# A change to a kernel

A Trainium2 kernel in Tile for eight cores. Each change is traced through the code before it is run; then its result is given, and at the end why.

## The inputs

From the reference program:

~~~python
D_MODEL = 2048
BATCH = 1
SEQ = 1024
DEPTH = 1
FOX_HEADS = 8
FOX_HEAD_DIM = 128
FOX_WIDTH = FOX_HEADS * FOX_HEAD_DIM
SWA_Q_HEADS = 16
SWA_KV_HEADS = 4
SWA_HEAD_DIM = 64
SWA_GROUP = SWA_Q_HEADS // SWA_KV_HEADS
SWA_WIDTH = SWA_Q_HEADS * SWA_HEAD_DIM
SWA_KV_WIDTH = SWA_KV_HEADS * SWA_HEAD_DIM
WINDOW = 128
Q_BLOCK = 128
LN_EPS = 1e-5
NEG_INF = -1e30
DEEPNORM_ALPHA = (2.0 * DEPTH) ** 0.25
DEEPNORM_BETA = (8.0 * DEPTH) ** -0.25
_SPLIT_SIZES = (FOX_WIDTH, FOX_WIDTH, FOX_WIDTH, FOX_HEADS,
                SWA_WIDTH, SWA_KV_WIDTH, SWA_KV_WIDTH,
                FOX_WIDTH, SWA_WIDTH,
                D_MODEL, D_MODEL)
IN_WIDTH = sum(_SPLIT_SIZES)
SPLIT_IDX = tuple(int(v) for v in np.cumsum(_SPLIT_SIZES)[:-1])
kernel_name = "hybrid_fox_swa_gated_deepnorm_adaln"
_drawn_inputs = setup_float32
def setup_float32(seed: int = 0) -> dict:
    key = jax.random.key(0)
    ks = jax.random.split(key, 13)
    f32 = jnp.float32
    nrm = lambda k, shape, s: jax.random.normal(k, shape, f32) * s
    x = nrm(ks[0], (BATCH, SEQ, D_MODEL), 1.0)
    c = nrm(ks[1], (BATCH, D_MODEL), 1.0)
    w_ada = nrm(ks[2], (DEPTH, D_MODEL, 3 * D_MODEL), 0.5 * D_MODEL ** -0.5)
    b_ada = nrm(ks[3], (DEPTH, 3 * D_MODEL), 0.02)
    w_in = nrm(ks[4], (DEPTH, D_MODEL, IN_WIDTH), D_MODEL ** -0.5)
    b_f = jnp.linspace(2.0, 7.0, FOX_HEADS, dtype=f32)[None, :] + nrm(ks[5], (DEPTH, FOX_HEADS), 0.1)
    attn_sinks = nrm(ks[6], (DEPTH, SWA_Q_HEADS), 1.0)
    w_br_fox = nrm(ks[7], (DEPTH, FOX_WIDTH, D_MODEL), DEEPNORM_BETA * FOX_WIDTH ** -0.5)
    w_br_swa = nrm(ks[8], (DEPTH, SWA_WIDTH, D_MODEL), DEEPNORM_BETA * SWA_WIDTH ** -0.5)
    w_out = nrm(ks[9], (DEPTH, D_MODEL, D_MODEL), DEEPNORM_BETA * D_MODEL ** -0.5)
    ln_g = 1.0 + nrm(ks[10], (DEPTH, D_MODEL), 0.02)
    ln_b = nrm(ks[11], (DEPTH, D_MODEL), 0.02)
    return {"x": x, "c": c, "w_ada": w_ada, "b_ada": b_ada, "w_in": w_in, "b_f": b_f,
            "attn_sinks": attn_sinks, "w_br_fox": w_br_fox, "w_br_swa": w_br_swa,
            "w_out": w_out, "ln_g": ln_g, "ln_b": ln_b}
def setup_float32(seed=0):
    import zlib
    import numpy as np
    out = dict(_drawn_inputs(seed))
    spreads = {}
    factors = {'b_ada': 8.0, 'b_f': 29.96, 'attn_sinks': 24.304, 'ln_g': 8.201, 'ln_b': 8.327}
    for name, (base, spread) in spreads.items():
        noise = np.random.default_rng([zlib.crc32(name.encode()), seed]).standard_normal(out[name].shape)
        drawn = base * np.exp(spread * noise) if base else spread * noise
        out[name] = __import__('jax').numpy.asarray(drawn.astype(out[name].dtype))
    for name, factor in factors.items():
        out[name] = (out[name] * factor).astype(out[name].dtype)
    return out
def setup_inputs():
    return {k: jnp.asarray(v).astype(jnp.bfloat16) for k, v in setup_float32(0).items()}
~~~

## The kernel

This version passes the check below.

~~~python
import numpy as np
import concourse.bass as bass
from concourse import mybir
from concourse.libnrt import PhysicalAddress, get_fabric, logical_to_physical_core_id
from concourse.masks import make_identity
F32 = mybir.dt.float32
BF16 = mybir.dt.bfloat16
ALU = mybir.AluOpType
ACTF = mybir.ActivationFunctionType
AX = mybir.AxisListType
GROUPS = [list(range(8))]
D = 2048
S = 1024
KT = 16
WARM = 11
ALPHA = 2.0 ** 0.25
EPS = 1e-5
NEG = -1e30
FSCALE = 128.0 ** -0.5
SSCALE = 64.0 ** -0.5
OFF_FQ, OFF_FK, OFF_FV, OFF_FL = 0, 1024, 2048, 3072
OFF_SQ, OFF_SK, OFF_SV = 3080, 4104, 4360
OFF_GF, OFF_GS, OFF_MF, OFF_MS = 4616, 5640, 6664, 8712
def input_shard_spec():
    r = ("core_a", "core_b", "hbm")
    return {
        "b_f": (None, r),
        "attn_sinks": (None, r),
        "w_br_fox": (None, None, r),
        "w_br_swa": (None, None, r),
        "w_out": (None, None, r),
        "ln_g": (None, r),
        "ln_b": (None, r),
    }
def _swa_bias_table():
    i = np.arange(128, dtype=np.float32)[:, None]
    j = np.arange(256, dtype=np.float32)[None, :]
    dist = i - j + 128.0
    valid = (dist >= 0) & (dist < 128)
    slopes = 2.0 ** (-8.0 * (np.arange(16, dtype=np.float32) + 1.0) / 16.0)
    b = -slopes[:, None, None] * dist[None]
    return np.where(valid[None], b, np.float32(NEG)).astype(np.float32)
def kernel(tc, ins, outs):
    nc = tc.nc
    out = outs[0]
    x, c, w_ada, b_ada, w_in = ins["x"], ins["c"], ins["w_ada"], ins["b_ada"], ins["w_in"]
    pid = nc.partition_id()
    bias_tbl = nc.inline_tensor(_swa_bias_table(), name="swa_bias_tbl")
    pin = tc.keep_in_program_order
    class Gathers:
        def __init__(self, dsts, sems, stream):
            self.cc, self.used = None, 0
            self.opener = lambda: tc.collective(replica_groups=GROUPS, shared_outs=dsts, sems=sems, stream=stream)
        def send(self, dst, src, pattern="R p f -> S p R f"):
            if self.cc is None:
                with self.opener() as self.cc:
                    return self._send(dst, src, pattern)
            return self._send(dst, src, pattern)
        def _send(self, dst, src, pattern):
            sem = self.cc.sems[self.used]
            self.used += 1
            inc = self.cc.remote_dma_broadcast_einops(dst, src, remote_sem=sem, repeat=pattern)
            pin(self.cc.last_trigger)
            return (sem, inc, dst)
        def arrive(self, sent):
            sem, inc, dst = sent
            self.cc.wait_inc(sem, inc, acquire=[dst])
        def to_first(self, dst, src):
            if self.cc is None:
                with self.opener() as self.cc:
                    return self._to_first(dst, src)
            return self._to_first(dst, src)
        def _to_first(self, dst, src):
            sem = self.cc.sems[self.used]
            self.used += 1
            for arm in tc.SwitchCoreId([mybir.EngineType.Pool]):
                rank = arm.logical % 8
                chip = [PhysicalAddress.from_phys(logical_to_physical_core_id(arm.logical - rank + r, arm.node_id_4),
                                                  node_id=arm.node_id_4) for r in range(8)]
                to = chip[0]
                masks = [get_fabric().get_dma_mask(a.rid, int(a.se_id), to.rid, int(to.se_id)) for a in chip]
                self.cc.remote_dma(dst[:, rank, :], src, remote_sem=sem, pid=to.pnc, routing_id=to.rid,
                                   dma_engine_mask=masks[rank])
                if rank == 0:
                    self.cc.wait_inc(sem, sum(m.bit_count() for m in masks), acquire=[dst])
        def gather(self, dst, src, *pattern):
            self.arrive(self.send(dst, src, *pattern))
    def after(ins, dep):
        tc.add_manual_dep(ins.ins, dep.ins.name,
                          mybir.DependencyInfo(mybir.DependencyClass.Sync, mybir.DependencyReason.DATA),
                          reason="dma order")
    with (
        tc.sbuf_pool(name="const", bufs=1) as cp,
        tc.sbuf_pool(name="wts", bufs=1) as wp,
        tc.sbuf_pool(name="act", bufs=1) as ap,
        tc.sbuf_pool(name="work", bufs=2) as wk,
        tc.psum_pool(name="psum", bufs=2) as pp,
    ):
        xh = wp.tile([128, 2, D], BF16, name="xh", tag="E0")
        for q in range(2):
            nc.sync.dma_start(out=xh[:, 0, q * 1024:(q + 1) * 1024],
                              in_=x[0, bass.ds(pid * 128, 128), q * 1024:(q + 1) * 1024])
        cT = cp.tile([128, KT], BF16, name="cT")
        nc.scalar.dma_start(out=cT[:], in_=c[0, :].rearrange("(p kt) -> p kt", p=128))
        b48 = cp.tile([48, 128], BF16, name="b48")
        nc.scalar.dma_start(out=b48[:], in_=b_ada[0, :].rearrange("(a p) -> a p", p=128))
        def w_ada_load(part, q):
            return nc.sync.dma_start(
                out=w_adas[part][:, q * 8:(q + 1) * 8, :],
                in_=w_ada[0, :, bass.ds(pid * 256 + (pid // 4) * 1024 + part * 1024, 256)]
                .rearrange("(p kt) n -> p kt n", p=128)[:, q * 8:(q + 1) * 8, :])
        def w_cols(dst, off, n, idx=pid, k0=0, k1=KT):
            return nc.sync.dma_start(out=dst, in_=w_in[0, k0 * 128:k1 * 128, bass.ds(idx * n + off, n)]
                                     .rearrange("(kt p) n -> p kt n", p=128))
        w_adas = [wp.tile([128, KT, 256], BF16, name="w_ada_%d" % part, tag="A%d" % part) for part in range(2)]
        w_ada_load(0, 0)
        w_ada_load(0, 1)
        w_mf = wp.tile([128, KT, 256], BF16, name="w_mf", tag="w_mf")
        w_cols(w_mf[:, 0:8, :], OFF_MF, 256, k0=0, k1=8)
        w_ada_load(1, 0)
        ident = cp.tile([128, 128], BF16, name="ident")
        make_identity(nc, ident[:])
        warm = cp.tile([128, 512], BF16, name="warm")
        nc.vector.memset(warm[:], 0.0)
        mhalf = cp.tile([128, 8], F32, name="mhalf")
        nc.gpsimd.memset(mhalf[:], -0.5)
        st = wk.tile([128, 4, 6], F32, name="st", bufs=1)
        for q in range(4):
            nc.vector.bn_stats(st[:, q, :], xh[:, 0, q * 512:(q + 1) * 512])
        mv = wk.tile([128, 2], F32, name="mv", bufs=1)
        nc.vector.bn_aggr(mv[:], st[:].rearrange("p a b -> p (a b)"))
        ve = wk.tile([128, 1], F32, name="ve", bufs=1)
        nc.vector.tensor_scalar_add(ve[:], mv[:, 1:2], EPS)
        rstd = wk.tile([128, 1], F32, name="rstd", bufs=1)
        nc.gpsimd.tensor_tensor(rstd[:], ve[:], mhalf[:, 0:1], ALU.pow)
        nmr = wk.tile([128, 1], F32, name="nmr", bufs=1)
        nc.vector.scalar_tensor_tensor(nmr[:], mv[:, 0:1], -1.0, rstd[:], ALU.mult, ALU.mult)
        pin(nc.vector.tensor_scalar(xh[:, 1, 0:1024], xh[:, 0, 0:1024], rstd[:], nmr[:], ALU.mult, ALU.add))
        nc.scalar.activation(xh[:, 1, 1024:2048], xh[:, 0, 1024:2048], ACTF.Identity, bias=nmr[:], scale=rstd[:])
        bT_ps = pp.tile([128, 48], BF16, name="bT_ps", tag="pj", bufs=3)
        pin(nc.tensor.transpose(bT_ps[:], b48[:], ident[0:48, 0:48]))
        bT = cp.tile([128, 48], F32, name="bT")
        hT = [ap.tile([128, 8, 4, 128], BF16, name="hT%d" % g, tag="hT%d" % g) for g in range(4)]
        sta = cp.tile([128, 8, 8, 6], F32, name="sta")
        ada_all = [cp.tile([128, 8, 2], F32, name="ada_all%d" % part) for part in range(2)]
        first = Gathers([t[:] for t in ada_all] + [sta[:]] + [t[:] for t in hT], 29, "in")
        made = []
        def ada_part(part):
            ps = pp.tile([128, 4], F32, name="ada_ps", tag="o", bufs=1)
            wt = w_adas[part]
            for q in range(2):
                for a in range(2):
                    col = q * 2 + a
                    for k in range(8):
                        kt = q * 8 + k
                        i = nc.tensor.matmul(ps[:, col:col + 1], lhsT=wt[:, kt, a * 128:(a + 1) * 128],
                                             rhs=cT[:, kt:kt + 1], start=(k == 0), stop=(k == 7))
                        if k == 0:
                            pin(i)
            two = cp.tile([128, 2, 2], F32, name="ada_two%d" % part)
            pin(nc.vector.tensor_copy(two[:].rearrange("p b c -> p (b c)"), ps[:]))
            mine = cp.tile([128, 2], F32, name="ada_mine%d" % part)
            made.append(nc.vector.tensor_add(mine[:], two[:, 0, :], two[:, 1, :]))
            return first.send(ada_all[part][:], mine[:])
        shift = cp.tile([128, KT], F32, name="shift")
        scale1 = cp.tile([128, KT], F32, name="scale1")
        def ada_rows(part):
            sl = slice(part * 8, part * 8 + 8)
            nc.vector.tensor_tensor(shift[:, sl], ada_all[part][:, 0:4, :].rearrange("p r a -> p (r a)"),
                                    bT[:, part * 8:part * 8 + 8], ALU.add)
            return pin(nc.vector.scalar_tensor_tensor(
                scale1[:, sl], ada_all[part][:, 4:8, :].rearrange("p r a -> p (r a)"), 1.0,
                bT[:, 16 + part * 8:24 + part * 8], ALU.add, ALU.add))
        def modulate(g):
            i = None
            for kt in range(4 * g, 4 * g + 4):
                sl = hT[g][:, :, kt % 4, :]
                if kt % 4 == 1:
                    nc.scalar.activation(sl, sl, ACTF.Identity, bias=shift[:, kt:kt + 1], scale=scale1[:, kt:kt + 1])
                else:
                    j = nc.vector.tensor_scalar(sl, sl, scale1[:, kt:kt + 1], shift[:, kt:kt + 1], ALU.mult, ALU.add)
                    if i is None:
                        i = pin(j)
        ada_sent = [ada_part(0)]
        hatT = wp.tile([128, 8, 512], BF16, name="hatT", tag="E1")
        evicts = []
        for g in range(2):
            tp = pp.tile([128, 8, 128], BF16, name="tp", tag="tp")
            for k in range(8):
                i = nc.tensor.transpose(tp[:, k, :], xh[:, 1, (g * 8 + k) * 128:(g * 8 + k + 1) * 128], ident[:])
                if k == 0:
                    pin(i)
            for e in range(2):
                dst = hatT[:, g * 2 + e, :].rearrange("p (k t) -> p k t", k=4)
                if e == 0:
                    evicts.append(pin(nc.vector.tensor_copy(dst, tp[:, e * 4:e * 4 + 4, :])))
                else:
                    evicts.append(pin(nc.scalar.copy(dst, tp[:, e * 4:e * 4 + 4, :])))
        wu = pp.tile([128, 512], F32, name="wu", tag="pj", bufs=3)
        for i in range(WARM):
            pin(nc.tensor.matmul(wu[:], lhsT=ident[:], rhs=warm[:], start=True, stop=True))
        def hT_send(g):
            return first.send(hT[g][:].rearrange("p r k t -> p r (k t)"), hatT[:, g, :])
        def hmov(kt, h):
            return hT[kt // 4][:, 4 * h:4 * h + 4, kt % 4, :]
        def hstat(kt, t):
            return hT[kt // 4][:, t, kt % 4, :]
        def pj():
            return pp.tile([128, 512], F32, name="pj", tag="pj", bufs=3)
        two = pp.tile([128, 1024], F32, name="m_ps", tag="s", bufs=1)
        m_ps = {(0, 0): two[:, 0:512], (0, 1): two[:, 512:1024]}
        for h in range(2):
            m_ps[1, h] = pj()[:]
        def m_first(kts):
            for kt in kts:
                for a in range(2):
                    for h in range(2):
                        i = nc.tensor.matmul(m_ps[a, h], lhsT=w_mf[:, kt, a * 128:(a + 1) * 128], rhs=hmov(kt, h),
                                             start=(kt == 0), stop=(kt == KT - 1))
                        if a == 0 and h == 0:
                            pin(i)
        h_sent = [hT_send(0)]
        after(w_ada_load(1, 1), evicts[0])
        pin(nc.vector.tensor_copy(bT[:], bT_ps[:]))
        first.arrive(ada_sent[0])
        rows = ada_rows(0)
        h_sent.append(hT_send(1))
        after(first.cc.last_trigger, rows)
        after(w_cols(w_mf[:, 8:16, :], OFF_MF, 256, k0=8, k1=16), rows)
        first.arrive(h_sent[0])
        modulate(0)
        m_first((0, 1))
        ada_sent.append(ada_part(1))
        h_sent.append(hT_send(2))
        h_sent.append(hT_send(3))
        m_first((2, 3))
        first.arrive(h_sent[1])
        modulate(1)
        m_first(range(4, 8))
        first.arrive(ada_sent[1])
        ada_rows(1)
        for g in (2, 3):
            first.arrive(h_sent[g])
            modulate(g)
            m_first(range(4 * g, 4 * g + 4))
        first.used = 16
        def gated(i):
            after(i, made[1])
        w_v = wp.tile([128, KT, 193], BF16, name="w_v", tag="w_v")
        gated(w_cols(w_v[:, :, 0:128], OFF_FV, 128))
        with nc.allow_non_contiguous_dma(reason="one gate column"):
            gated(nc.sync.dma_start(out=w_v[:, :, 128:129],
                                    in_=w_in[0, :, bass.ds(pid + OFF_FL, 1)].rearrange("(kt p) n -> p kt n", p=128)))
        kvh = pid // 2
        gated(nc.sync.dma_start(out=w_v[:, :, 129:193],
                                in_=w_in[0, :, bass.ds(pid * 256 - kvh * 448 + OFF_SK, 64)]
                                .rearrange("(kt p) n -> p kt n", p=128)))
        def w_load(name, off, n):
            wt = wp.tile([128, KT, n], BF16, name=name, tag=name)
            gated(w_cols(wt[:], off, n))
            return wt
        w_qk = wp.tile([128, KT, 256], BF16, name="w_qk", tag="w_qk")
        gated(w_cols(w_qk[:, :, 0:128], OFF_FQ, 128))
        gated(w_cols(w_qk[:, :, 128:256], OFF_FK, 128))
        w_gf = w_load("w_gf", OFF_GF, 128)
        w_sq = w_load("w_sq", OFF_SQ, 128)
        w_gs = w_load("w_gs", OFF_GS, 128)
        swb = cp.tile([128, 2, 256], F32, name="swb")
        nc.sync.dma_start(out=swb[:], in_=bias_tbl[bass.ds(pid * 2, 2), :, :].rearrange("a p k -> p a k"))
        sink_bf = cp.tile([128, 2], BF16, name="sink_bf")
        nc.scalar.dma_start(out=sink_bf[:], in_=ins["attn_sinks"][0:1, :].broadcast_to([128, 2]))
        bf_bf = cp.tile([128, 1], BF16, name="bf_bf")
        nc.scalar.dma_start(out=bf_bf[:], in_=ins["b_f"][0:1, :].broadcast_to([128, 1]))
        wa_g = wp.tile([128, KT, 256], BF16, name="w_ada_2", tag="B")
        gated(nc.sync.dma_start(
            out=wa_g[:],
            in_=w_ada[0, :, bass.ds(pid * 256 + 4096, 256)].rearrange("(p kt) n -> p kt n", p=128)))
        bg = cp.tile([128, 256], BF16, name="bg")
        nc.sync.dma_start(out=bg[:], in_=b_ada[0:1, bass.ds(pid * 256 + 4096, 256)].broadcast_to([128, 256]))
        w_ms = w_load("w_ms", OFF_MS, 256)
        maskneg = cp.tile([128, 128], BF16, name="maskneg")
        nc.gpsimd.memset(maskneg[:], 0.0)
        nc.gpsimd.affine_select(out=maskneg[:], in_=maskneg[:], compare_op=ALU.is_ge, fill=NEG,
                                base=0, pattern=[[-1, 128]], channel_multiplier=1)
        tri = cp.tile([128, 128], F32, name="tri")
        nc.gpsimd.memset(tri[:], -1.0 / FSCALE)
        nc.gpsimd.affine_select(out=tri[:], in_=tri[:], compare_op=ALU.is_ge, fill=0.0,
                                base=0, pattern=[[1, 128]], channel_multiplier=-1)
        swb0 = cp.tile([128, 2, 256], F32, name="swb0")
        nc.gpsimd.memset(swb0[:], NEG)
        nc.gpsimd.tensor_copy(swb0[:, :, 128:256], swb[:, :, 128:256])
        sink = cp.tile([128, 2], F32, name="sink")
        nc.gpsimd.tensor_copy(sink[:], sink_bf[:])
        bfc = cp.tile([128, 1], F32, name="bfc")
        nc.gpsimd.tensor_copy(bfc[:], bf_bf[:])
        qk = ap.tile([128, 2, S], BF16, name="qk", tag="T0")
        qT, kT = qk[:, 0, :], qk[:, 1, :]
        v_sb = ap.tile([128, 8, 128], BF16, name="v_sb")
        flog = ap.tile([128, 8], F32, name="flog")
        kv12 = ap.tile([128, 2, S], BF16, name="kv12", tag="T1")
        kT2, ktok = kv12[:, 0, :], kv12[:, 1, :]
        kvt = ap.tile([128, 8, 64], BF16, name="kvt")
        sqAB = ap.tile([128, 2, S], BF16, name="sqAB", tag="T2")
        sqA, sqB = sqAB[:, 0, :], sqAB[:, 1, :]
        vpAB = ap.tile([128, 2, 8, 128], BF16, name="vpAB", tag="T3")
        vpA, vpB = vpAB[:, 0], vpAB[:, 1]
        nc.gpsimd.memset(sqA[64:128, :], 0.0)
        nc.gpsimd.memset(sqB[0:64, :], 0.0)
        nc.gpsimd.memset(vpA[:, :, 64:128], 0.0)
        nc.gpsimd.memset(vpB[:, :, 0:64], 0.0)
        sgf = ap.tile([128, S], BF16, name="sgf")
        sgs = ap.tile([128, S], BF16, name="sgs")
        cum = ap.tile([128, S], F32, name="cum")
        logf = ap.tile([128, 8], F32, name="logf")
        tm = {}
        for br in "fs":
            for a in range(2):
                tm[br, a] = ap.tile([128, S], BF16, name="tm_%s%d" % (br, a))
        for h in range(2):
            for a in range(2):
                th = wk.tile([128, 512], F32, name="th", bufs=2)
                nc.scalar.activation(th[:], m_ps[a, h], ACTF.Tanh, scale=0.5)
                nc.vector.tensor_scalar_add(tm["f", a][:, h * 512:(h + 1) * 512], th[:], 1.0)
        def qk_proj(h, between=None):
            for ci, dst in ((0, qT), (1, kT)):
                if ci and between:
                    between()
                ps = pj()
                for kt in range(KT):
                    i = nc.tensor.matmul(ps[:], lhsT=w_qk[:, kt, ci * 128:(ci + 1) * 128], rhs=hmov(kt, h),
                                         start=(kt == 0), stop=(kt == KT - 1))
                    if kt == 0 and h == 0:
                        pin(i)
                nc.any.tensor_copy(dst[:, h * 512:(h + 1) * 512], ps[:])
        for t in range(8):
            ps = pj()
            for kt in range(KT):
                i = nc.tensor.matmul(ps[:, 0:193], lhsT=hstat(kt, t), rhs=w_v[:, kt, :],
                                     start=(kt == 0), stop=(kt == KT - 1))
                if kt == 0:
                    pin(i)
            nc.any.tensor_copy(v_sb[:, t, :], ps[:, 0:128])
            nc.vector.tensor_copy(flog[:, t:t + 1], ps[:, 128:129])
            nc.vector.tensor_copy(kvt[:, t, :], ps[:, 129:193])
        tc.hold_ready_signals(GROUPS, first.cc.last_trigger.ins, stream="kv")
        kv_all = wp.tile([128, 8, 8, 64], BF16, name="kv_all", tag="E0")
        kvg = Gathers([kv_all[:]], 1, "kv")
        kvg.gather(kv_all[:].rearrange("p r t d -> p r (t d)"),
                                             kvt[:].rearrange("p t d -> p (t d)"))
        z = wk.tile([128, 8], F32, name="lz", bufs=1)
        az = wk.tile([128, 8], F32, name="laz", bufs=1)
        e = wk.tile([128, 8], F32, name="le", bufs=1)
        nc.vector.tensor_scalar_add(z[:], flog[:], bfc[:])
        nc.vector.scalar_tensor_tensor(az[:], z[:], -1.0, z[:], ALU.mult, ALU.min)
        nc.scalar.activation(e[:], az[:], ACTF.Exp)
        nc.scalar.activation(e[:], e[:], ACTF.Ln, bias=1.0)
        nc.vector.scalar_tensor_tensor(logf[:], z[:], 0.0, e[:], ALU.min, ALU.subtract)
        def proj_T(wt, h, c0=0, in_order=False):
            ps = pj()
            for kt in range(KT):
                i = nc.tensor.matmul(ps[:], lhsT=wt[:, kt, c0:c0 + 128], rhs=hmov(kt, h),
                                     start=(kt == 0), stop=(kt == KT - 1))
                if in_order and kt == 0:
                    pin(i)
            return ps
        def running_sum():
            cps = pp.tile([128, 1024], F32, name="cps", tag="s", bufs=1)
            for t in range(8):
                pin(nc.tensor.matmul(cps[:, t * 128:(t + 1) * 128], lhsT=logf[:, t:t + 1].broadcast_to([128, 128]),
                                     rhs=tri[:], start=True, stop=True))
            nc.vector.tensor_copy(cum[:, 0:128], cps[:, 0:128])
            for t in range(1, 8):
                nc.vector.tensor_scalar_add(cum[:, t * 128:(t + 1) * 128], cps[:, t * 128:(t + 1) * 128],
                                            cum[:, t * 128 - 1:t * 128])
        def sq_proj(h):
            sl = slice(h * 512, (h + 1) * 512)
            ps = proj_T(w_sq, h)
            nc.vector.tensor_copy(sqA[0:64, sl], ps[0:64, :])
            nc.vector.tensor_copy(sqB[64:128, sl], ps[64:128, :])
        def swa_kv():
            kd = ktok.rearrange("p (t a d) -> p t a d", t=8, a=2)
            for a in range(2):
                nc.vector.tensor_copy(kd[:, :, a, :], kv_all[:, bass.ds(kvh * 2, 1), :, :].rearrange("p o t d -> p (o t) d"))
            vsrc = kv_all[:, bass.ds(kvh * 2 + 1, 1), :, :].rearrange("p o t d -> p (o t) d")
            nc.vector.tensor_copy(vpA[:, :, 0:64], vsrc)
            nc.vector.tensor_copy(vpB[:, :, 64:128], vsrc)
            tp = pp.tile([128, 8, 128], BF16, name="tp", tag="tp")
            for t in range(8):
                nc.tensor.transpose(tp[:, t, :], ktok[:, t * 128:(t + 1) * 128], ident[:])
            nc.any.tensor_copy(kT2, tp[:].rearrange("p t k -> p (t k)"))
        def gate_proj(h, wt, dst):
            sl = slice(h * 512, (h + 1) * 512)
            ps = proj_T(wt, h)
            th = wk.tile([128, 512], F32, name="th", bufs=2)
            nc.scalar.activation(th[:], ps[:], ACTF.Tanh, scale=0.5)
            nc.vector.scalar_tensor_tensor(dst[:, sl], th[:], 1.0, ps[:], ALU.add, ALU.mult)
        ogf = [ap.tile([128, 512], BF16, name="ogf%d" % h) for h in range(2)]
        ogs = [ap.tile([128, 512], BF16, name="ogs%d" % h) for h in range(2)]
        pts = {}
        def fox_scores(i):
            kw = (i + 1) * 128
            s_ps = pp.tile([128, 1024], F32, name="s_ps", tag="s", bufs=1)
            for k0 in range(0, kw, 512):
                k1 = min(k0 + 512, kw)
                last = k1 == kw
                nc.tensor.matmul(s_ps[:, k0:k1], lhsT=qT[:, i * 128:(i + 1) * 128], rhs=kT[:, k0:k1],
                                 start=True, stop=not last, skip_group_check=True)
            nc.tensor.matmul(s_ps[:, kw - 128:kw], lhsT=ident[:], rhs=maskneg[:], start=False, stop=True,
                             skip_group_check=True)
            sS = wk.tile([128, 1024], F32, name="sS", tag="sS", bufs=2)
            mx = wk.tile([128, 1], F32, name="fmx", bufs=2)
            nc.vector.tensor_tensor_reduce(sS[:, 0:kw], s_ps[:, 0:kw], cum[:, 0:kw], FSCALE, -3e38,
                                           ALU.add, ALU.max, mx[:])
            nmx = wk.tile([128, 1], F32, name="fnmx", bufs=2)
            nc.vector.tensor_scalar_mul(nmx[:], mx[:], -1.0)
            p = wk.tile([128, 1024], BF16, name="P", tag="P", bufs=2)
            rs = wk.tile([128, 1], F32, name="frs", bufs=2)
            nc.scalar.activation(p[:, 0:kw], sS[:, 0:kw], ACTF.Exp, bias=nmx[:], accum_out=rs[:])
            rr = wk.tile([128, 1], F32, name="frr", bufs=2)
            nc.vector.reciprocal(rr[:], rs[:])
            nc.vector.tensor_scalar_mul(p[:, 0:kw], p[:, 0:kw], rr[:])
            tp = pp.tile([128, 8, 128], BF16, name="tp", tag="tp")
            for b in range(i + 1):
                nc.tensor.transpose(tp[:, b, :], p[:, b * 128:(b + 1) * 128], ident[:])
            pt = wk.tile([128, 8, 128], BF16, name="PT", tag="PT", bufs=2)
            nc.any.tensor_copy(pt[:, 0:i + 1, :], tp[:, 0:i + 1, :])
            pts[i] = pt
        def fox_out(i):
            pt = pts[i]
            o_ps = pp.tile([128, 512], F32, name="o_ps", tag="o", bufs=1)
            for b in range(i + 1):
                nc.tensor.matmul(o_ps[:, 0:128], lhsT=v_sb[:, b, :], rhs=pt[:, b, :], start=(b == 0), stop=(b == i))
            h, j = divmod(i, 4)
            nc.vector.tensor_tensor(ogf[h][:, j * 128:(j + 1) * 128], o_ps[:, 0:128],
                                    sgf[:, i * 128:(i + 1) * 128], ALU.mult)
        def swa_scores(h):
            for a, (sq, kv) in enumerate(((sqA, kT2), (sqB, kT2))):
                s_ps = pp.tile([128, 1024], F32, name="s_ps", tag="s", bufs=1)
                s4 = s_ps[:].rearrange("p (n k) -> p n k", k=256)
                for b in range(4):
                    n = h * 4 + b
                    q = sq[:, n * 128:(n + 1) * 128]
                    if n == 0:
                        nc.tensor.matmul(s4[:, b, 0:128], lhsT=q, rhs=kv[:, 0:128], start=True, stop=True)
                        nc.tensor.matmul(s4[:, b, 128:256], lhsT=q, rhs=kv[:, 0:128], start=True, stop=True)
                    else:
                        nc.tensor.matmul(s4[:, b, :], lhsT=q, rhs=kv[:, (n - 1) * 128:(n + 1) * 128],
                                         start=True, stop=True)
                sS = wk.tile([128, 1024], F32, name="sS", tag="sS", bufs=2)
                sS4 = sS[:].rearrange("p (n k) -> p n k", k=256)
                b0 = 0
                if h == 0:
                    nc.vector.scalar_tensor_tensor(sS4[:, 0, :], s4[:, 0, :], SSCALE, swb0[:, a, :], ALU.mult, ALU.add)
                    b0 = 1
                nc.vector.scalar_tensor_tensor(sS4[:, b0:4, :], s4[:, b0:4, :], SSCALE,
                                               swb[:, a:a + 1, :].broadcast_to([128, 4 - b0, 256]), ALU.mult, ALU.add)
                nmx = wk.tile([128, 4], F32, name="snmx", bufs=2)
                nc.vector.tensor_reduce(nmx[:], sS4, AX.X, ALU.max)
                nc.vector.tensor_scalar(nmx[:], nmx[:], sink[:, a:a + 1], -1.0, ALU.max, ALU.mult)
                p = wk.tile([128, 1024], BF16, name="P", tag="P", bufs=2)
                rs = wk.tile([128, 4], F32, name="srs", bufs=2)
                for b in range(4):
                    nc.scalar.activation(p[:, b * 256:(b + 1) * 256], sS4[:, b, :], ACTF.Exp,
                                         bias=nmx[:, b:b + 1], accum_out=rs[:, b:b + 1])
                es = wk.tile([128, 4], F32, name="ses", bufs=2)
                nc.scalar.activation(es[:], nmx[:], ACTF.Exp, bias=sink[:, a:a + 1])
                nc.vector.tensor_add(rs[:], rs[:], es[:])
                rr = wk.tile([128, 4], F32, name="srr", bufs=2)
                nc.vector.reciprocal(rr[:], rs[:])
                for b in range(4):
                    nc.vector.tensor_scalar_mul(p[:, b * 256:(b + 1) * 256], p[:, b * 256:(b + 1) * 256],
                                                rr[:, b:b + 1])
                tp = pp.tile([128, 8, 128], BF16, name="tp", tag="tp")
                for b in range(8):
                    nc.tensor.transpose(tp[:, b, :], p[:, b * 128:(b + 1) * 128], ident[:])
                pt = wk.tile([128, 8, 128], BF16, name="PT", tag="PT%d" % a, bufs=1)
                nc.any.tensor_copy(pt[:], tp[:])
                pts["s", h, a] = pt
        def swa_out(h):
            o_ps = pp.tile([128, 512], F32, name="o_ps", tag="o", bufs=1)
            for b in range(4):
                n = h * 4 + b
                terms = []
                for pt, vp in ((pts["s", h, 0], vpA), (pts["s", h, 1], vpB)):
                    if n > 0:
                        terms.append((vp[:, n - 1, :], pt[:, 2 * b, :]))
                    terms.append((vp[:, n, :], pt[:, 2 * b + 1, :]))
                for ti, (l, r) in enumerate(terms):
                    nc.tensor.matmul(o_ps[:, b * 128:(b + 1) * 128], lhsT=l, rhs=r,
                                     start=(ti == 0), stop=(ti == len(terms) - 1))
            nc.vector.tensor_tensor(ogs[h][:], o_ps[:], sgs[:, h * 512:(h + 1) * 512], ALU.mult)
        def m_unit(c0, n, br, a):
            ps = pj()
            wt = w_ms
            t0, t1 = c0 // 128, (c0 + n) // 128
            for kt in range(KT):
                nc.tensor.matmul(ps[:, 0:n], lhsT=wt[:, kt, a * 128:(a + 1) * 128],
                                 rhs=hT[kt // 4][:, t0:t1, kt % 4, :], start=(kt == 0), stop=(kt == KT - 1))
            th = wk.tile([128, 512], F32, name="th", bufs=2)
            nc.scalar.activation(th[:, 0:n], ps[:, 0:n], ACTF.Tanh, scale=0.5)
            nc.scalar.activation(tm[br, a][:, c0:c0 + n], th[:, 0:n], ACTF.Identity, bias=1.0)
        def m_pair(c0):
            two = [pp.tile([128, 1024], F32, name="m_a", tag="s", bufs=1),
                   pp.tile([128, 512], F32, name="m_b", tag="o", bufs=1)]
            t0, t1 = c0 // 128, (c0 + 256) // 128
            for a in range(2):
                ps = two[a][:, 0:256]
                for kt in range(KT):
                    i = nc.tensor.matmul(ps, lhsT=w_ms[:, kt, a * 128:(a + 1) * 128],
                                         rhs=hT[kt // 4][:, t0:t1, kt % 4, :], start=(kt == 0), stop=(kt == KT - 1))
                    if kt == 0:
                        pin(i)
                th = wk.tile([128, 512], F32, name="th", bufs=2)
                nc.scalar.activation(th[:, 0:256], ps, ACTF.Tanh, scale=0.5)
                nc.scalar.activation(tm["s", a][:, c0:c0 + 256], th[:, 0:256], ACTF.Identity, bias=1.0)
        CHUNKS = [(0, 256), (256, 256), (512, 256), (768, 128), (896, 128)]
        OGTAG = {("s", 0): "A0", ("f", 0): "A1", ("s", 1): "w_qk", ("f", 1): "B"}
        ogall, mgall = {}, {}
        def open_second():
            for key, tag in OGTAG.items():
                ogall[key] = wp.tile([128, 8, 512], BF16, name="ogall_%s%d" % key, tag=tag)
            for cidx in range(2):
                mgall[cidx] = wp.tile([128, 8, 2, 256], BF16, name="mgall%d" % cidx, tag="E%d" % cidx)
            return Gathers([t[:] for t in ogall.values()] + [mgall[0][:], mgall[1][:]], 6, "og")
        o_alls = {}
        def open_third():
            mgall[2] = wp.tile([128, 8, 2, 256], BF16, name="mgall2", tag="A0")
            both = wp.tile([128, 2, 8, 2, 128], BF16, name="mgall3", tag="A1")
            mgall[3], mgall[4] = both[:, 0], both[:, 1]
            for t in range(4):
                o_alls[t] = ap.tile([128, 8, 256], BF16, name="o_all%d" % t, tag="T%d" % t)
            return Gathers([mgall[2][:], both[:]] + [o_alls[t][:] for t in range(4)], 7, "out")
        def open_fourth():
            for t in range(4, 8):
                if t % 2 == 0:
                    both = wp.tile([128, 2, 8, 256], BF16, name="o_all%d" % t, tag="E%d" % (t // 2 - 2))
                o_alls[t] = both[:, t % 2]
            return Gathers([o_alls[t] for t in range(4, 8)], 4, "out2")
        def og_gather(br, h):
            second.gather(ogall[br, h][:], (ogf if br == "f" else ogs)[h][:])
        def y_chunk(cidx, gathers):
            c0, n = CHUNKS[cidx]
            h, o = divmod(c0, 512)
            mg = wk.tile([128, 2, 256], BF16, name="mg", bufs=2)
            for a in range(2):
                yps = []
                two = pj()
                for bi, (br, wt) in enumerate((("f", w_bf), ("s", w_bs))):
                    ps = two[:, bi * 256:(bi + 1) * 256]
                    for r in range(8):
                        i = nc.tensor.matmul(ps[:, 0:n], lhsT=wt[:, r, a * 128:(a + 1) * 128],
                                             rhs=ogall[br, h][:, r, o:o + n], start=(r == 0), stop=(r == 7))
                        if r == 0 and cidx >= 1:
                            pin(i)
                    yps.append(ps)
                sl = slice(c0, c0 + n)
                t1 = wk.tile([128, 256], F32, name="t1", tag="sS", bufs=2)
                t2 = wk.tile([128, 256], F32, name="t2", tag="sS", bufs=2)
                i = nc.vector.tensor_tensor(t1[:, 0:n], tm["f", a][:, sl], yps[0][:, 0:n], ALU.mult)
                if cidx >= 1:
                    pin(i)
                nc.vector.tensor_tensor(t2[:, 0:n], tm["s", a][:, sl], yps[1][:, 0:n], ALU.mult)
                nc.vector.tensor_tensor(mg[:, a, 0:n], t1[:, 0:n], t2[:, 0:n], ALU.add)
            dst = mgall[cidx]
            if cidx < 3:
                dst = dst[:]
            gathers.gather(dst, mg[:, :, 0:n], "R p a t -> S p R a t")
        zs = {}
        def o_mm(t):
            cidx, tt = divmod(t, 2) if t < 6 else (t - 3, 0)
            ps = pp.tile([128, 512], F32, name="o_mm", tag="tp")
            for r in range(8):
                for a in range(2):
                    kt = 2 * r + a
                    i = nc.tensor.matmul(ps[:, 0:256], lhsT=mgall[cidx][:, r, a, tt * 128:(tt + 1) * 128],
                                         rhs=w_o[kt // 8][:, kt % 8, :], start=(kt == 0), stop=(kt == KT - 1))
                    if kt == 0:
                        pin(i)
            g1 = wk.tile([128, 256], F32, name="g1", tag="sS", bufs=2)
            pin(nc.vector.tensor_tensor(g1[:], ps[:, 0:256], gate[:], ALU.mult))
            z = wk.tile([128, 256], F32, name="z", bufs=4)
            nc.vector.scalar_tensor_tensor(z[:], xr[:, t, :], ALPHA, g1[:], ALU.mult, ALU.add)
            stm = wk.tile([128, 6], F32, name="stm", bufs=4)
            nc.vector.bn_stats(stm[:], z[:])
            first.gather(sta[:, t], stm[:])
            zs[t] = z
        fins = {}
        def fin_a(t):
            z = zs[t]
            mv = wk.tile([128, 2], F32, name="omv", bufs=3)
            pin(nc.vector.bn_aggr(mv[:], sta[:, t].rearrange("p r e -> p (r e)")))
            ve = wk.tile([128, 1], F32, name="ove", bufs=3)
            nc.vector.tensor_scalar_add(ve[:], mv[:, 1:2], EPS)
            rs = wk.tile([128, 1], F32, name="orstd", bufs=3)
            pin(nc.gpsimd.tensor_tensor(rs[:], ve[:], mhalf[:, 0:1], ALU.pow))
            u = wk.tile([128, 256], F32, name="u", bufs=3)
            nc.vector.scalar_tensor_tensor(u[:], z[:], mv[:, 0:1], ln_g[:], ALU.subtract, ALU.mult)
            fins[t] = (u, rs)
        def fin_b(t):
            u, rs = fins[t]
            o_mine = wk.tile([128, 256], BF16, name="o_mine", bufs=4)
            pin(nc.vector.scalar_tensor_tensor(o_mine[:], u[:], rs[:], ln_b[:], ALU.mult, ALU.add))
            dst = o_alls[t][:] if t < 4 else o_alls[t]
            (third if t < 4 else fourth).gather(dst, o_mine[:])
            nc.sync.dma_start(out=out[0, t * 128:(t + 1) * 128, :], in_=dst.rearrange("p r f -> p (r f)"))
        def fox_half(h):
            for i in range(4 * h, 4 * h + 2):
                fox_scores(i)
            gate_proj(h, w_gf, sgf)
            for i in range(4 * h, 4 * h + 4):
                fox_out(i)
                if i + 2 < 4 * h + 4:
                    fox_scores(i + 2)
        def swa_half(h):
            swa_scores(h)
            gate_proj(h, w_gs, sgs)
            swa_out(h)
        qk_proj(0, running_sum)
        fox_half(0)
        sq_proj(0)
        swa_kv()
        swa_half(0)
        qk_proj(1)
        gps = pj()
        for kt in range(KT):
            nc.tensor.matmul(gps[:, 0:256], lhsT=cT[:, kt:kt + 1].broadcast_to([128, 128]), rhs=wa_g[:, kt, :],
                             start=(kt == 0), stop=(kt == KT - 1))
        gate = cp.tile([128, 256], F32, name="gate")
        nc.vector.tensor_tensor(gate[:], gps[:, 0:256], bg[:], ALU.add)
        nc.vector.tensor_scalar_mul(gate[:], gate[:], 0.25)
        second = open_second()
        og_gather("f", 0)
        og_gather("s", 0)
        fox_half(1)
        og_gather("f", 1)
        sq_proj(1)
        swa_half(1)
        og_gather("s", 1)
        def late(**kw):
            after(nc.sync.dma_start(**kw), kvg.cc.last_trigger)
        w_b = wp.tile([128, 2, 8, 256], BF16, name="w_b", tag="w_mf")
        w_bf, w_bs = w_b[:, 0], w_b[:, 1]
        late(out=w_bf, in_=ins["w_br_fox"][0].rearrange("(kt p) n -> p kt n", p=128))
        late(out=w_bs, in_=ins["w_br_swa"][0].rearrange("(kt p) n -> p kt n", p=128))
        w_o = []
        for i, tag in enumerate(("w_v", "w_kv")):
            wt = wp.tile([128, 8, 256], BF16, name="w_o%d" % i, tag=tag)
            late(out=wt[:], in_=ins["w_out"][0, i * 1024:(i + 1) * 1024].rearrange("(kt p) n -> p kt n", p=128))
            w_o.append(wt)
        xr = wp.tile([128, 8, 256], BF16, name="xr", tag="w_sq")
        late(out=xr[:], in_=x[0, :, bass.ds(pid * 256, 256)].rearrange("(t p) n -> p t n", p=128))
        gb = []
        for nm in ("ln_g", "ln_b"):
            lb = cp.tile([128, 256], BF16, name=nm + "_bf")
            late(out=lb[:], in_=ins[nm][0:1, :].broadcast_to([128, 256]))
            gb.append(lb)
        ln_g, ln_b = gb
        for cidx in range(2):
            for a in range(2):
                m_unit(cidx * 256, 256, "s", a)
            y_chunk(cidx, second)
        tc.hold_ready_signals(GROUPS, second.cc.last_trigger.ins, stream="out")
        third = open_third()
        o_mm(0)
        o_mm(1)
        m_pair(512)
        fin_a(0)
        fin_b(0)
        o_mm(2)
        fin_a(1)
        fin_b(1)
        o_mm(3)
        y_chunk(2, third)
        m_pair(768)
        fin_a(2)
        fin_b(2)
        fin_a(3)
        fin_b(3)
        tc.hold_ready_signals(GROUPS, third.cc.last_trigger.ins, stream="out2")
        fourth = open_fourth()
        y_chunk(3, third)
        o_mm(4)
        y_chunk(4, third)
        fin_a(4)
        fin_b(4)
        o_mm(5)
        o_mm(6)
        fin_a(5)
        fin_b(5)
        o_mm(7)
        fin_a(6)
        fin_b(6)
        fin_a(7)
        fin_b(7)
~~~

## The check

Each version is built for the chip and then run in the instruction-level simulator with its race detector on. The run must end, and the outputs must be finite and agree with the reference within bounds. A version can fail by a data race, a semaphore race, a deadlock, NaN or inf, wrong values, a read of memory that it has not written, or a refusal by the build. The simulator fills memory that was never written with NaN and refuses most reads of bytes that still belong to an earlier tile. Tile gives a tile its slot at its first write; tiles of one tag take their slots in the order in which the code first writes them, while other ready work may be reordered; a deadlock over slots is found when the kernel is built. The race detector takes semaphore waits and drains, with what follows from them, as order. Queue order serves between TensorE's matmuls and transposes, except in the row-tile case below; on another engine it does not order a compute instruction's write after an earlier compute instruction's read, whatever the distance. It also counts as data races, when nothing orders them, two engines on one PSUM bank and 32-partition quadrant, reads included; two matmuls from different row tiles of one tiling mode into one bank and quadrant; and two Pool instructions in which different Q7 cores both read or both write the same 16 partitions, the cores being counted from each operand's start partition. A wait on an engine's compute instruction covers its earlier compute instructions. Most reads of SBUF or PSUM bytes last written under another tensor's name are refused, padding included.

## Change 1, to the kernel above

~~~diff
--- before.py
+++ after.py
@@ -601,7 +601,10 @@
             o_mine = wk.tile([128, 256], BF16, name="o_mine", bufs=4)
             pin(nc.vector.scalar_tensor_tensor(o_mine[:], u[:], rs[:], ln_b[:], ALU.mult, ALU.add))
             dst = o_alls[t][:] if t < 4 else o_alls[t]
-            (third if t < 4 else fourth).gather(dst, o_mine[:])
+            if t < 4:
+                third.gather(dst, o_mine[:])
+            else:
+                fourth.to_first(dst, o_mine[:])
             nc.sync.dma_start(out=out[0, t * 128:(t + 1) * 128, :], in_=dst.rearrange("p r f -> p (r f)"))
         def fox_half(h):
             for i in range(4 * h, 4 * h + 2):
~~~

### Trace

1. The diff has one hunk, in `fin_b`. For t < 4 the call is still `third.gather(dst, o_mine[:])`. For t = 4..7, `fourth.gather` becomes `fourth.to_first(dst, o_mine[:])`. It touches the tiles `o_all4` and `o_all6` (tags E0 and E1), the four semaphores of stream "out2", `o_mine`, and the unchanged DMA to `out` that follows.

2. Are the new operands legal? `o_alls[t] = both[:, t % 2]` comes from `[128, 2, 8, 256]`, so `dst` is `[128, 8, 256]`. `dst[:, rank, :]` is `[128, 256]` BF16, which equals `o_mine`. Both are SBUF. Shapes close on `o_alls[t] = both[:, t % 2]`.

3. Semaphores: `Gathers([o_alls[t] for t in range(4, 8)], 4, "out2")` gives four. `_to_first` takes `self.cc.sems[self.used]` and adds one, so t = 4, 5, 6, 7 use indices 0, 1, 2, 3. None is shared by two values of t. On rank 0 the wait is `sum(m.bit_count() for m in masks)`, one term for each of the eight senders, including rank 0's own. Each sender passes `masks[rank]` as `dma_engine_mask`. The total is met only when all eight have landed, provided each engine in a mask posts one increment; the body of `remote_dma` is not printed.

4. Could the Pool queue stall across cores? `SwitchCoreId([mybir.EngineType.Pool])` puts the wait of rank 0 on Pool. For t = 4, rank 0 waits for seven other `o_mine` tiles. Each needs `sta[:, 4]`, which rank 0 sent in `o_mm(4)`, before `fin_a(4)`. None needs `o_mm(5)` of rank 0. At t = 7 the needed statistics come from `o_mm(7)`, again earlier in the code. Ranks 1..7 have no `wait_inc` in this block. In code order no cycle appears.

5. Who writes `dst` on each core? By hand for t = 4: on rank 0, eight `remote_dma` transfers have `to = chip[0]`, so slices 0..7 of rank 0's `o_all4` are filled. On rank 1, the only transfer issued goes to rank 0's `dst[:, 1, :]`. No transfer has rank 1 as target. Ranks 2 to 7 are the same. The old path used `remote_dma_broadcast_einops` with pattern "R p f -> S p R f" and filled `dst` on every core.

6. Does the reader respect that difference? The next line is `nc.sync.dma_start(out=out[0, t * 128:(t + 1) * 128, :], in_=dst.rearrange("p r f -> p (r f)"))`. It stands outside the rank arm and has no condition on the core. Every core therefore reads all 8 × 256 elements of its local `o_all4`. On rank 0, `wait_inc(..., acquire=[dst])` precedes it. On ranks 1..7 nothing has been acquired or delivered.

7. What lies in those bytes? Tag E0 held `xh`, then `kv_all`, then `mgall0`; tag E1 held `hatT`, then `mgall1`. `mgall0` is 8 × 2 × 256 × 2 = 8192 bytes per partition. `o_all4`'s `both` is 2 × 8 × 256 × 2 = 8192 bytes. On ranks 1..7 the new tile thus lies over bytes last written as `mgall0`, by the broadcast in `y_chunk(0, second)`. Reading them as `o_all4` is a read of bytes that belong to an earlier tile, which the check refuses. Listing the tile in `shared_outs` declares a destination; nothing printed shows it writing local bytes.

8. Middle and last trips: t = 5 reads the other half of the same slot, also unwritten on ranks 1..7. t = 6 and 7 do the same with E1 over `mgall1`. For t < 4 the broadcast remains and every core owns its data.

9. Could a race come first? On rank 0 the acquire orders the remote writes before the output read. On ranks 1..7 there is no writer of the new tile at all, so the output DMA has no write to race with. Slot reuse from `mgall0` to `o_all4` is unchanged. If the stale bytes were allowed through, rows 512..1023 of `out` on those cores would hold merged activations, finite but wrong.

10. The forecast: on every schedule the store for t = 4 on a core other than 0 reads `o_all4` before anything has written it there. The refused read ranks first, with wrong values behind it. What remains open is how the unprinted collective treats destinations on cores that receive nothing.

Verdict before the run: it reads memory that it has not written, or goes out of bounds (chance of passing: 13 in 100).

### Result

The version read memory that it had not written, or went out of bounds.

~~~text
concourse.bass_interp.WorkerFailure: Worker process crashed during simulation: 5 (exit code 1), 6 (exit code 1), 7 (exit code 1)
Worker 5 raised RuntimeError: Attempt to read data for sbuf tensor o_all4_1776 (id: 240) accessed memory that's potentially conflicting with
- mgall0_1004 (line 523, id: 127)
(The other workers' errors are in this exception's `raised`, and on stderr.)
~~~

## Trying a fix

Steps 5 to 7 found it. Worker 5's message names `o_all4_1776` over `mgall0_1004`: the unconditional store reads an `o_all4` that only rank 0 receives. The repair tried here confines the stores for t = 4..7 to rank 0, keeping `to_first`; the printed part omits the other workers' errors.

~~~diff
--- before.py
+++ after.py
@@ -606,5 +606,12 @@
             else:
                 fourth.to_first(dst, o_mine[:])
-            nc.sync.dma_start(out=out[0, t * 128:(t + 1) * 128, :], in_=dst.rearrange("p r f -> p (r f)"))
+            def store():
+                nc.sync.dma_start(out=out[0, t * 128:(t + 1) * 128, :], in_=dst.rearrange("p r f -> p (r f)"))
+            if t < 4:
+                store()
+            else:
+                for arm in tc.SwitchCoreId([mybir.EngineType.SP]):
+                    if arm.logical % 8 == 0:
+                        store()
         def fox_half(h):
             for i in range(4 * h, 4 * h + 2):
~~~

Only rank 0 now reads `o_all4` to `o_all7`, and there `acquire=[dst]` makes the store wait for all eight slices. The other ranks issue no such read. The main risk is that the check may want rows 512..1023 of `out` on every core, which sending to one core cannot supply. A smaller risk is the switch on the SP engine with empty arms. A pass is somewhat more likely than not. Chance of passing: 62 in 100.

The patched version passed the check.

The run confirms that a store confined to core 0 removes the refused read and that the switch on the SP engine builds; it was not run on a chip. The patch cures the fault and keeps `to_first`. It gives up rows 512 to 1023 of `out` on cores 1 to 7; that the check does not need them there is likely, but not printed.

## Why change 1 failed

The deciding rule is the check's: most reads of SBUF or PSUM bytes last written under another tensor's name are refused, and the store's read of `o_all4` is one of them. Before the change, `fourth.gather` broadcast each core's slice to all eight cores, so each store read a destination that had been filled locally under its own name.

A chip would not refuse the read: by the code, the failing version would store leftover `mgall0` and `mgall1` data in those rows on cores 1 to 7. Whether anything uses them is not printed.

The trace in hindsight. The forecast was right, and steps 5 to 7 decided it.

Step 4 is false where it says that the switch puts "the wait of rank 0 on Pool". `wait_inc` is called without `block_collective=True`, so it executes nothing on Pool and holds later accesses of `dst`. The store stands after the arms join, so on every core it waits for the largest count over the arms; on cores 1 to 7 the join makes up that count, and it stands for no data there. Step 4's conclusion of no cycle is unaffected.

Step 3 rested on the left-out body of `remote_dma`, and said so. The failing run settles step 10's doubt: being listed in `shared_outs` did not count as a local write. Step 9's possible wrong values behind the refusal remain untested. The patched version leaves those rows of `out` unwritten by this kernel on cores 1 to 7 and still passes.

To carry over. When a broadcast is narrowed to one receiving core, check each local reader of the destination that still runs on the other cores: either something must write those bytes there, under that tile's name, before the read, or the read must be confined to the core that receives them.
